# A change to a kernel

A Trainium2 kernel in raw Bass. Each change is traced through the code before it is run; then its result is given, and at the end why.

## The inputs

From the reference program:

~~~python
D_MODEL = 1024
BATCH = 1
SEQ = 512
DEPTH = 1
CHUNK = 64
CONV_WIDTH = 512
CONV_KERNEL = 31
RWKV_WIDTH = 512
RWKV_HEAD = 64
RWKV_HEADS = RWKV_WIDTH // RWKV_HEAD
LORA_W = 64
LORA_A = 64
LORA_G = 128
N_EXPERTS = 64
TOP_K = 8
N_GROUPS = 8
TOPK_GROUPS = 4
D_EXPERT = 256
D_SHARED = 256
ROUTED_SCALE = 2.5
EXPERT_BLOCK = 256
RMS_EPS = 1e-6
LN_EPS = 1e-5
GN_EPS = 64e-5
COL_CONV = 2 * CONV_WIDTH
COL_RWKV = 3 * RWKV_WIDTH + LORA_W + LORA_A + LORA_G
COL_GATE = 2 * D_MODEL
D_IN = COL_CONV + COL_RWKV + COL_GATE
kernel_name = 'hybrid_conv_rwkv7_moe_stream_encoder'
_drawn_inputs = setup_inputs
def setup_inputs(seed: int = 0) -> dict:
    key = jax.random.key(seed)
    keys = jax.random.split(key, 40)
    counter = [0]
    def nk():
        k = keys[counter[0]]
        counter[0] += 1
        return k
    def nrm(shape, scale):
        return jax.random.normal(nk(), shape, jnp.float32) * scale
    def gain(shape):
        return 1.0 + nrm(shape, 0.05)
    L, D, CW, RW = DEPTH, D_MODEL, CONV_WIDTH, RWKV_WIDTH
    return {
        'x': nrm((BATCH, SEQ, D), 1.0),
        'c': nrm((BATCH, D), 1.0),
        'w_ada': nrm((L, D, 6 * D), 0.5 * D ** -0.5),
        'b_ada': nrm((L, 6 * D), 0.02),
        'norm_mix_pre': gain((L, D)),
        'norm_mix_post': gain((L, D)),
        'norm_ffn_pre': gain((L, D)),
        'norm_ffn_post': gain((L, D)),
        'w_in': nrm((L, D, D_IN), D ** -0.5),
        'mu_shift': jax.random.uniform(nk(), (L, COL_RWKV), jnp.float32),
        'conv_w': nrm((L, CONV_KERNEL, CW), CONV_KERNEL ** -0.5),
        'conv_b': nrm((L, CW), 0.02),
        'conv_ln_g': gain((L, CW)),
        'conv_ln_b': nrm((L, CW), 0.02),
        'p_conv': nrm((L, CW, D), CW ** -0.5),
        'w0': nrm((L, RW), 1.0) - 1.5,
        'w2': nrm((L, LORA_W, RW), LORA_W ** -0.5),
        'a0': nrm((L, RW), 0.5),
        'a2': nrm((L, LORA_A, RW), 0.5 * LORA_A ** -0.5),
        'g2': nrm((L, LORA_G, RW), LORA_G ** -0.5),
        'k_k': 0.85 + nrm((L, RW), 0.05),
        'k_a': gain((L, RW)),
        'r_k': nrm((L, RWKV_HEADS, RWKV_HEAD), 0.1),
        'gn_g': gain((L, RW)),
        'gn_b': nrm((L, RW), 0.02),
        'p_rwkv': nrm((L, RW, D), RW ** -0.5),
        'w_o': nrm((L, D, D), D ** -0.5),
        'w_router': nrm((L, D, N_EXPERTS), D ** -0.5),
        'b_router': nrm((L, N_EXPERTS), 0.01),
        'we_gate': nrm((L, N_EXPERTS, D, D_EXPERT), D ** -0.5),
        'we_up': nrm((L, N_EXPERTS, D, D_EXPERT), D ** -0.5),
        'we_down': nrm((L, N_EXPERTS, D_EXPERT, D), D_EXPERT ** -0.5),
        'ws_gate': nrm((L, D, D_SHARED), D ** -0.5),
        'ws_up': nrm((L, D, D_SHARED), D ** -0.5),
        'ws_down': nrm((L, D_SHARED, D), D_SHARED ** -0.5),
    }
def setup_inputs(seed=0):
    import zlib
    import numpy as np
    out = dict(_drawn_inputs(seed))
    spreads = {}
    factors = {'norm_ffn_post': 4.123, 'conv_b': 2.874, 'conv_ln_b': 3.646, 'k_k': 3.247, 'gn_b': 5.184}
    for name, (base, spread) in spreads.items():
        noise = np.random.default_rng([zlib.crc32(name.encode()), seed]).standard_normal(out[name].shape)
        drawn = base * np.exp(spread * noise) if base else spread * noise
        out[name] = __import__('jax').numpy.asarray(drawn.astype(out[name].dtype))
    for name, factor in factors.items():
        out[name] = (out[name] * factor).astype(out[name].dtype)
    return out
~~~

## The kernel

This version passes the check below. Parts that the changes do not touch are left out, as marked.

~~~python
from contextlib import ExitStack
import concourse.bass as bass
from concourse import mybir
F32 = mybir.dt.float32
F32R = mybir.dt.float32r
BF16 = mybir.dt.bfloat16
I32 = mybir.dt.int32
U32 = mybir.dt.uint32
ALU = mybir.AluOpType
ACT = mybir.ActivationFunctionType
AX = mybir.AxisListType
P = 128
D = 1024
# ... lines 14 to 25 left out
NE, NG, PER, TOPK, TOPG = 64, 8, 8, 8, 4
DE = 256
# ... lines 28 to 30 left out
N = 512
class Link:
# ... lines 33 to 38 left out
    def wait(self, count=None):
        self.engine.wait_ge(self.semaphore, self.count if count is None else count)
# ... lines 41 to 43 left out
class Memory:
# ... lines 45 to 50 left out
    def bank(self, name, shape=None):
        return self.stack.enter_context(self.nc.psum_tensor(name, shape or [P, N], F32))
    def sem(self, name):
        self.semaphores.append(self.nc.alloc_semaphore(name=name))
        return self.semaphores[-1]
# ... lines 56 to 68 left out
ADA = 6 * D // N
IN_SLICES = ([(o, N) for o in range(0, COL_CONV, N)]
             + [(COL_CONV + o, N) for o in range(0, 3 * RW, N)]
             + [(COL_CONV + COL_RWKV + o, N) for o in range(0, COL_GATE, N)]
             + [(COL_CONV + 3 * RW, COL_RWKV - 3 * RW)])
RING1 = 3
FIRST = 4
# ... lines 76 to 86 left out
DIRECT = (2, 1, 1, 2)
Z_TILES = [(s, t) for s, (_, w) in enumerate(IN_SLICES) for t in range(w // P)]
NZ_RWKV, NZ_CONV, NZ_GATE = COL_RWKV // P, COL_CONV // P, COL_GATE // P
Z_KINDS = ([("value", i) for i in range(NZ_CONV // 2)] + [("sigmoid", i) for i in range(NZ_CONV // 2)]
# ... lines 91 to 93 left out
def mod_part(keep, i):
    return keep.mod[:, i * N:i * N + N] if i < ADA - 2 else keep.gate2[:, (i - ADA + 2) * N:(i - ADA + 3) * N]
def project(nc, w, keep, mix):
    with ExitStack() as stack:
        m = Memory(nc, stack)
        with ExitStack() as first_use:
            mf = Memory(nc, first_use)
            x = mf.sb("x1", [P, NT, D])
            ring = mf.sb("ring1", [P, RING1, KD, N])
            hT = mf.sb("hT", [P, KD, S])
        h_hi = m.sb("h_hi", [P, KD, S], F32R)
        ring_lo = m.sb("ring_lo", [P, RING1, KD, N], F32R)
        h_lo = m.sb("h_lo", [P, KD, S], F32R)
        acc = mix.acc = m.sb("ada_acc", [P, 2, N])
# ... lines 108 to 115 left out
        wide = m.sb("wide", [P, N])
# ... lines 117 to 168 left out
        def exact(ap):
            return ap.bitcast(F32)
# ... lines 171 to 174 left out
        def _(sp):
            sp.dma_start(x[:, :, :], w["x"][0].rearrange("(t p) d -> p t d", p=P)).then_inc(s_x, 16)
            for item, slot in STREAM:
# ... lines 178 to 184 left out
                if kind == "ada":
                    at, width, source = i * N, N, w["w_ada"][0]
                else:
                    (at, width), source = IN_SLICES[i], w["w_in"][0]
                parts = ((0, PAIR, s_half), (PAIR, N, s_slot[slot])) if item == ("in", 0) else ((0, width, s_slot[slot]),)
# ... lines 190 to 199 left out
                if kind == "ada" and i >= FIRST:
                    if i == FIRST:
                        sp.wait_ge(s_zero, 1)
                    sp.dma_start(wide[0:1, :], w["b_ada"][0:1, i * N:(i + 1) * N]).then_inc(s_brow, 16)
# ... lines 204 to 224 left out
        def _(act):
# ... lines 226 to 228 left out
            act.dma_start(crow[2 * KD:, :], w["b_ada"][0, 0:FIRST * N].rearrange("(r n) -> r n", n=P)).then_inc(s_crow, 16)
# ... lines 230 to 243 left out
            act.activation(mean_sq[:, :], sums[:, :], ACT.Copy, scale=1.0 / D, bias=RMS_EPS).then_inc(s_sq, 1)
            act.wait_ge(s_rstd, 1)
            for t in range(0, NT, 2):
                act.activation(x[:, t, :], x[:, t, :], ACT.Copy, scale=rstd[:, t:t + 1]).then_inc(s_xA, 1)
            for k in range(KD):
                act.wait_ge(s_ht, k + 1)
                act.activation(hT[:, k, :], pt[k % 2][:, :], ACT.Copy).then_inc(s_hA, 1)
            def split(b):
# ... lines 252 to 257 left out
                act.activation(w_hi[:, b % 2, :, :], pair(ring, b), ACT.Copy).then_inc(s_whi, 1)
            def high(k):
                act.activation(h_hi[:, k, :], hT[:, k, :], ACT.Identity, scale=modcol[:, KD + k:KD + k + 1],
                               bias=modcol[:, k:k + 1]).then_inc(s_hhi, 1)
            act.wait_ge(s_colV, 2)
            for k in range(KD // 2):
                high(k)
# ... lines 265 to 270 left out
            for k in range(KD // 2, KD):
                high(k)
            split(1)
            act.wait_ge(s_vec, 2)
            for n, (s, t) in enumerate(Z_TILES):
# ... lines 276 to 278 left out
                if kind == "rwkv":
                    act.activation(mix.zr[:, i, :], z[:, :], ACT.Copy,
                                   scale=keep.one_minus_mu[:, i:i + 1]).then_inc(s_zA, 1)
                elif kind == "value":
                    act.activation(upad[:, i, CK - 1:], z[:, :], ACT.Copy).then_inc(s_zA, 1)
                elif kind == "sigmoid":
# ... lines 285 to 294 left out
        def _(pe):
# ... lines 296 to 298 left out
            def columns_of(i, rows, column, first, last):
                for q in range(N // P):
                    at = i // 2 * (N // P) + q
                    mm = pe.matmul(pm[i % 2][:, at:at + 1], rows[:, q * P:(q + 1) * P], column,
                                   start=(first and i < 2 and q == 0), stop=(last and i >= 2 and q == N // P - 1))
# ... lines 304 to 323 left out
            for k in range(KD):
                if k >= 2:
                    pe.wait_ge(s_hA, k - 1)
                for t in range(NT):
                    last = pe.transpose(pt[k % 2][:, t * P:(t + 1) * P], x[:, t, k * P:(k + 1) * P], keep.ident[:, :])
                last.then_inc(s_ht, 1)
# ... lines 330 to 341 left out
            def first_pair(ks, low):
                for k in ks:
                    if not low:
                        pe.wait_ge(s_hhi, k + 1)
                        pe.wait_ge(s_hlo, k + 1)
                    for n in range(2):
                        cs = slice(n * P, (n + 1) * P)
                        if low:
                            last = pe.matmul(pz[n][:, :], pair(ring_lo, 0)[:, k, cs], h_hi[:, k, :], start=False, stop=(k == KD - 1))
                            if k == KD - 1:
                                last.then_inc(s_z, 1)
# ... lines 353 to 362 left out
            for n, (s, t) in enumerate(Z_TILES):
# ... lines 364 to 374 left out
                for k in range(KD):
                    for i, (weights, h) in enumerate(((w_hi[:, b % 2, k, cs], h_hi), (w_hi[:, b % 2, k, cs], h_lo),
                                                      (w_lo[:, k, cs], h_hi))):
                        last = pe.matmul(pz[n % 3][:, :], weights, h[:, k, :],
                                         start=(k == 0 and i == 0), stop=(k == KD - 1 and i == 2))
                last.then_inc(s_z, 1)
# ... lines 381 to 383 left out
        def _(dve):
# ... lines 385 to 394 left out
            def ada_partial(i):
# ... lines 396 to 402 left out
                first = DIRECT[i] if i < FIRST else 0
                for k in range(first, KD):
                    c_k = keep.silu_c[:, k:k + 1]
                    if i >= FIRST and k == 0:
                        dve.wait_ge(s_brow, 16 * (i - FIRST + 1))
                        last = nc.vector.scalar_tensor_tensor(out=acc[:, i % 2, :], in0=ring[:, slot, k, :], scalar=c_k,
                                                              in1=wide[:, :], op0=ALU.mult, op1=ALU.add)
                    elif k == first:
                        last = nc.vector.tensor_scalar(acc[:, i % 2, :], ring[:, slot, k, :], c_k, None, ALU.mult)
                    else:
                        last = nc.vector.scalar_tensor_tensor(out=acc[:, i % 2, :], in0=ring[:, slot, k, :], scalar=c_k,
                                                              in1=acc[:, i % 2, :], op0=ALU.mult, op1=ALU.add)
                    if i >= FIRST and k == KD // 2 - 1:
                        last.then_inc(s_lateV, 1)
                        dve.wait_ge(s_lateV, i - FIRST + 1)
                        slot_wait(dve, ("ada", i))
                    elif k < KD - 1:
                        link(last)
                    if i == FIRST - 1 and k == first + 2:
                        columns(0)
                last.then_inc(s_ada, 1)
# ... lines 424 to 440 left out
            def h_low(k):
# ... lines 442 to 448 left out
                nc.vector.tensor_tensor(h_lo[:, k, :], hT[:, k, :], exact(h_hi[:, k, :]), ALU.subtract).then_inc(s_hlo, 1)
            def weights_low(b):
                dve.wait_ge(s_whi, b + 1)
                nc.vector.tensor_tensor(pair(ring_lo, b), pair(ring, b), exact(w_hi[:, b % 2, :, :]), ALU.subtract).then_inc(s_wlo, 1)
# ... lines 453 to 473 left out
            def conv_taps(first, end):
                for product in range(first, end):
# ... lines 476 to 486 left out
            for n, (s, t) in enumerate(Z_TILES):
# ... lines 488 to 492 left out
                elif kind == "sigmoid":
# ... lines 494 to 501 left out
                lead = min(2, count)
                conv_taps(made, made + lead)
                if n % 2 and n // 2 + 2 < len(Z_TILES) // 2:
                    weights_low(n // 2 + 2)
                conv_taps(made + lead, made + count)
# ... lines 507 to 510 left out
def rwkv(nc, w, keep, mix):
    with ExitStack() as stack:
# ... lines 513 to 518 left out
        m.sb("loras_and_g2", [P, 2, N])
# ... lines 520 to 526 left out
        before, upto = faded[:, :, :, 0:P], faded[:, :, :, 1:]
# ... lines 528 to 553 left out
        psum = m.bank("all_banks", [P, 8 * N])
# ... lines 555 to 603 left out
        def bank(i):
            return psum[:, i * N:(i + 1) * N]
        def two(i, parts=slice(0, P)):
            return psum[parts, i * N:(i + 2) * N].rearrange("p (h t) -> p h t", h=HEADS)
# ... lines 608 to 676 left out
        def _(act):
# ... lines 678 to 683 left out
            def middle(r):
                act.wait_ge(s_scan, r + 1)
                act.activation(mid[:, r, :], cum[:, r, P // 2 - 1::P], ACT.Copy).then_inc(s_half, 1)
# ... lines 687 to 719 left out
            for r in range(RT_):
                act.wait_ge(s_lora, 2 * RT_ + r + 1)
                act.activation(gate_r[:, r, :], bank(4 + r), ACT.Copy).then_inc(s_loraA, 1)
            for r in range(RT_):
                act.wait_ge(s_rksum, r + 1)
                act.activation(bonus[:, r, :], bank(r), ACT.Copy).then_inc(s_rkA, 1)
# ... lines 726 to 728 left out
            for c in range(NT):
                act.wait_ge(s_T, c + 1)
                for q in range(2):
                    act.activation(ABT[:, c, RT_ * q:RT_ * q + RT_, :], tiles(2 * c + q), ACT.Copy).then_inc(s_TA, 1)
            def take_k(c):
# ... lines 734 to 737 left out
                act.activation(K_tok, bank(2), ACT.Copy).then_inc(s_KA, 1)
            def take_v(c):
# ... lines 740 to 744 left out
                act.activation(filled(Vpad), by_head(3), ACT.Copy).then_inc(s_VA, 1)
            def take_g0(c):
                act.wait_ge(s_G0, c + 1)
                act.wait_ge(s_pair, KINDS * c + 2)
                act.activation(k_[:, :, span(c)], tiles(2), ACT.Copy).then_inc(s_G0A, 1)
            def take_y0(c):
                act.wait_ge(s_Y0, c + 1)
                act.wait_ge(s_bonus, RT_)
                act.activation(v_[:, :, span(c)], tiles(3), ACT.Copy).then_inc(s_Y0A, 1)
            def take_kv(c):
                act.wait_ge(s_KV, c + 1)
                for q in range(2):
                    act.activation(KV[half(q), c, :, :], tiles(2)[half(q), :, half(q)], ACT.Copy).then_inc(s_KVA, 1)
            def take_b(c):
                act.wait_ge(s_B, c + 1)
                act.activation(aB[:, :, span(c)], tiles(3), ACT.Copy).then_inc(s_BA, 1)
            def take_z32(c):
# ... lines 762 to 764 left out
                for rows, cols in BLOCKS32:
                    act.activation(Z[rows, :, cols], two(4, rows)[:, :, cols], ACT.Copy).then_inc(s_z32A, 1)
            def take_x32(c):
                act.wait_ge(s_x32, c + 1)
                for rows, cols in BLOCKS32:
                    act.activation(XS[rows, c, :, cols], two(6, rows)[:, :, cols], ACT.Copy).then_inc(s_x32A, 1)
            def take_xt32(c):
                act.wait_ge(s_xt32, c + 1)
                for cols, rows in BLOCKS32:
                    act.activation(XTS[rows, c, :, cols], two(4, rows)[:, :, cols], ACT.Copy).then_inc(s_xt32A, 1)
            def take_z64(c):
                act.wait_ge(s_z64, c + 1)
                act.activation(Z[HD:P, :, 0:HD], two(6, slice(HD, P))[:, :, 0:HD], ACT.Copy).then_inc(s_z64A, 1)
            def take_xt64(c):
                act.wait_ge(s_xt64, c + 1)
                act.activation(XTS[0:HD, c, :, HD:P], two(4, slice(0, HD))[:, :, HD:P], ACT.Copy).then_inc(s_xt64A, 1)
# ... lines 781 to 794 left out
            for c in range(LAST_C):
# ... lines 796 to 801 left out
                if c == 0:
                    act.wait_ge(s_cm, 1)
                    act.activation(conv_stat, bank(4), ACT.Copy, scale=1.0 / CW).then_inc(s_cmV, 1)
# ... lines 805 to 1039 left out
        def _(dve):
# ... lines 1041 to 1051 left out
            for r in range(RT_):
                dve.wait_ge(s_half, r + 1)
                chunks = cum[:, r, :].rearrange("p (c t) -> p c t", c=NT)
                V.tensor_tensor(chunks, chunks, wide(mid[:, r, :].unsqueeze(2), [P, NT, P]), ALU.subtract).then_inc(s_cc, 1)
# ... lines 1056 to 1163 left out
            def conv_centre(r):
                V.tensor_tensor(co[:, r, :], co[:, r, :], conv_stat, ALU.subtract).then_inc(s_cd, 1)
# ... lines 1166 to 1209 left out
def merge_route(nc, w, keep, mix, moe):
    with ExitStack() as stack:
# ... lines 1212 to 1235 left out
        scores, biased, sel, gated, left, rank = (old(NT, NE) for _ in range(6))
# ... lines 1237 to 1240 left out
        before = old(P)
# ... lines 1242 to 1258 left out
        s_y = m.sem("p3_rwkv_out")
# ... lines 1260 to 1282 left out
        def cols(half):
            return slice(half * N, half * N + N)
        @block.sync
        def _(sp):
# ... lines 1287 to 1292 left out
            sp.wait_ge(s_y, RT_)
# ... lines 1294 to 1329 left out
        def _(act):
# ... lines 1331 to 1341 left out
            def mean(kind, t):
                link(act.activation(mean_sq[:, kind, t:t + 1], sums[:, kind, t, 0:1], ACT.Identity, bias=sums[:, kind, t, 1:2]))
                act.activation(mean_sq[:, kind, t:t + 1], mean_sq[:, kind, t:t + 1], ACT.Copy, scale=1.0 / D,
# ... lines 1345 to 1362 left out
            def take_turned(t):
                act.wait_ge(s_t, 2 * t + 1)
                if t == 0:
                    act.wait_ge(s_y, RT_)
                    act.wait_ge(s_iota, 1)
                act.activation(h2T[:, 0:4, t * P:(t + 1) * P], bank[4][:, :].rearrange("p (k s) -> p k s", k=4),
                               ACT.Copy).then_inc(s_tA, 1)
# ... lines 1370 to 1372 left out
            def sigmoid(t):
# ... lines 1374 to 1388 left out
            sigmoid(0)
            score(NT - 1)
            for t in range(NT):
                if t < NT - 1:
                    sigmoid(t + 1)
# ... lines 1394 to 1396 left out
                act.activation(hT[:, t % 2, :, :], bank[4][:, 0:2 * P].rearrange("p (k s) -> p k s", k=2),
                               ACT.Copy).then_inc(s_htA, 1)
                act.wait_ge(s_dn, t + 1)
                for half in range(2):
                    act.activation(moe.shared[:, t, cols(half)], bank[5 + half][:, :], ACT.Copy).then_inc(s_dnA, 1)
        @block.tensor
        def _(pe):
# ... lines 1404 to 1409 left out
            for j, (p_w, src, s_in, s_ready) in enumerate(((p_conv, co, s_pc, None), (p_rwkv, y, s_pr, s_y))):
# ... lines 1411 to 1475 left out
            def places():
# ... lines 1477 to 1506 left out
            places()
# ... lines 1508 to 1513 left out
        def _(dve):
# ... lines 1515 to 1520 left out
            def gate_product(n):
# ... lines 1522 to 1524 left out
                gated = V.tensor_tensor(gates[:, n, :], gates[:, n, :], bank[5 + n % 3][:, :], ALU.mult)
# ... lines 1526 to 1536 left out
            for r in range(RT_):
# ... lines 1538 to 1542 left out
                V.tensor_tensor(y[:, r, :], y[:, r, :], mix.gate_r[:, r, :], ALU.mult).then_inc(s_y, 1)
# ... lines 1544 to 1576 left out
            def select():
# ... lines 1578 to 1603 left out
                for t in range(NT):
                    link.sign(V.match_replace(out=left[:, t, :], in_to_replace=top8[:, t, :], in_values=biased[:, t, :],
                                              imm_value=-2.0 * BIG))
                link.wait()
                V.tensor_tensor(sel, left, biased, ALU.is_lt).then_inc(s_sel, 1)
            def tabulate():
# ... lines 1610 to 1615 left out
                link.sign(V.tensor_tensor(rank, rank, sel, ALU.subtract))
# ... lines 1617 to 1625 left out
                for j in range(3):
                    link(V.tensor_copy(parts[:, :, :, j], whole))
                    if j < 2:
                        link(V.tensor_tensor(whole, whole, parts[:, :, :, j], ALU.subtract))
            def hidden(t):
# ... lines 1631 to 1647 left out
            hidden(0)
            select()
            hidden(1)
            tabulate()
            dve.wait_ge(s_pos, 1)
            link(V.tensor_scalar(left, sel, -1.0, 4.0 * S, ALU.add, ALU.mult))
            link.sign(V.tensor_tensor(moe.place[:, :, :], left, bank[7][:, 0:NT * NE].rearrange("p (t e) -> p t e", t=NT), ALU.add))
# ... lines 1655 to 1661 left out
            hidden(2)
# ... lines 1663 to 1676 left out
            hidden(3)
            dve.wait_ge(s_blkp, 1)
            V.tensor_copy(moe.blocks[0:1, :, :].rearrange("p a b -> p (a b)"), bank[0][0:1, 0:2 * P]).then_inc(s_done, 1)
def plan_experts(nc, m, w, keep, moe):
    moe.RING = 4
    with ExitStack() as first_use:
        raw = Memory(nc, first_use)
        gate_up = [moe.x1] + [raw.sb(f"gate_up{i}", [P, NT, D]) for i in range(1, moe.RING)]
    low = [moe.low0] + [m.sb(f"gate_up_low{i}", [P, 2, KD, DE], F32R) for i in range(1, moe.RING)]
    moe.gate_up = [t[:, :, :].rearrange("p a d -> p (a d)").rearrange("p (j k n) -> p j k n", j=2, k=KD) for t in gate_up]
    moe.low = low
    order = (2, 1, 0, 3)
    moe.gate_up, moe.low = [moe.gate_up[i] for i in order], [moe.low[i] for i in order]
    down_at = nc.sbuf_base
    moe.down = m.sb("down_ring", [P, moe.RING, 2, D])
    moe.down_low = m.over("down_low", [P, moe.RING, 2, D], F32R, down_at)
    moe.place = m.sb("place", [P, NT, NE])
    moe.parts = m.sb("table_parts", [P, NT, NE, 3, 3], BF16)
    moe.iota = m.sb("iota", [P, S])
    moe.blocks = m.sb("blocks", [1, 2, P], I32)
    moe.n_blocks = m.sb("n_blocks", [1, 1], I32)
    moe.offsets = m.sb("offsets", [P, 2])
    moe.xg = m.sb("xg", [P, 4, D])
    moe.s_gate_up = [m.sem(f"expert_gate_up{i}_in") for i in range(moe.RING)]
    moe.s_down = [m.sem(f"expert_down{i}_in") for i in range(moe.RING)]
    moe.rows = nc.dram_tensor("expert_rows", (S * TOPK, D), F32, kind="Internal").ap()
    halves = [w["we_gate"][0].rearrange("e (p k) n -> e p k n", k=KD), w["we_up"][0].rearrange("e (p k) n -> e p k n", k=KD)]
    last = w["we_down"][0].rearrange("e (p k) n -> e p k n", k=2)
    def of(part, expert):
        return part[expert] if isinstance(expert, int) else part[bass.ds(expert, 1)].rearrange("a p k n -> (a p) k n")
    def load_gate_up(engine, expert, slot):
        for j, part in enumerate(halves):
            engine.dma_start(moe.gate_up[slot][:, j, :, :], of(part, expert)).then_inc(moe.s_gate_up[slot], 16)
    def load_down(engine, expert, slot):
        engine.dma_start(moe.down[:, slot, :, :], of(last, expert)).then_inc(moe.s_down[slot], 16)
    moe.load_gate_up, moe.load_down = load_gate_up, load_down
def experts(nc, w, keep, moe):
    with ExitStack() as stack:
        m = Memory(nc, stack)
        RING = moe.RING
        hot = m.sb("hot", [P, 2, NT, P], BF16)
        column = m.sb("column", [P, 2, NT, 9], BF16)
        number = m.sb("number", [P, 4, 3])
        tokens = m.sb("tokens", [P, 4, 1], U32)
        row_ids = m.sb("row_ids", [P, 4, 1], U32)
        x_hi, x_lo = m.sb("x_hi", [P, 2, KD, P], F32R), m.sb("x_lo", [P, 2, KD, P], F32R)
        w_hi = m.sb("gate_up_high", [P, 2, 2, KD, DE], F32R)
        down_hi = m.sb("down_high", [P, D], F32R)
        sig = m.sb("sig5", [P, DE])
        hid = m.sb("hid", [P, DE])
        hT_hi, hT_lo = m.sb("hT_high", [P, P], F32R), m.sb("hT_low", [P, P], F32R)
        hT_exact = m.sb("hT_exact", [P, P])
        y = m.sb("y5", [P, 2, D])
        carrier = m.sb("carrier", [1, 2])
        px = [m.bank(f"px{i}") for i in range(2)]
        pgu = [m.bank(f"p_gate_up{i}") for i in range(2)]
        py = [m.bank(f"py{i}") for i in range(2)]
        ph, pid = m.bank("ph"), m.bank("pid")
        s_gather, s_scatter = m.sem("p5_gather_may_start"), m.sem("p5_scatter_may_start")
        s_hot = m.sem("p5_one_hot")
        s_hi, s_lo = m.sem("p5_weights_high"), m.sem("p5_weights_low")
        s_id = m.sem("p5_numbers_product")
        s_sum = m.sem("p5_numbers_whole")
        s_num, s_rows = m.sem("p5_token_numbers"), m.sem("p5_row_numbers")
        s_xg = [m.sem(f"p5_gathered{i}") for i in range(4)]
        s_x = m.sem("p5_x_turned")
        s_xhi, s_xlo = m.sem("p5_x_high"), m.sem("p5_x_low")
        s_gu = m.sem("p5_gate_up")
# ... lines 1745 to 1751 stand in the diff
        STEPS = (MAXB + 3) // 4 * 4
        PIECES = 4
        GROUP = 3
        def exact(ap):
            return ap.bitcast(F32)
        def piece(i):
            return slice(i * KD // PIECES, (i + 1) * KD // PIECES)
        def steps(engine, stages, last=None):
            most = max(lead for lead, _ in stages)
            for i in range(-most, 4):
                for lead, code in stages:
                    if i + lead >= 0 and (i >= 0 or i + lead < lead):
                        code(i + lead, i + lead, True)
            with engine.Fori(1, MAIN // 4) as turn:
                for u in range(4):
                    for lead, code in stages:
                        code(4 * turn + (u + lead), u + lead, True)
            count = engine.value_load(moe.n_blocks[0:1, 0:1], min_val=NE, max_val=MAXB)
            with engine.Fori(0, (STEPS - MAIN) // (4 * GROUP)) as group:
                with engine.If(4 * GROUP * group < count - MAIN):
                    with engine.Fori(0, GROUP) as step:
                        turn = group * GROUP + (step + MAIN // 4)
                        with engine.If(4 * turn < count):
                            for u in range(4):
                                for lead, code in stages:
                                    with engine.If(4 * turn + (u + lead) < count):
                                        code(4 * turn + (u + lead), u + lead, False)
                                        if last is not None and lead == 0:
                                            last(4 * turn + u, u)
        def split_of(engine, semaphore, b, i):
            engine.wait_ge(semaphore, PIECES * b + (i + 1))
        def taken(engine, semaphore, b, back):
            if isinstance(b, int) and b < back:
                return
            engine.wait_ge(semaphore, b - back + 1)
        def slot_done(engine, semaphores, b, u, per):
            if isinstance(b, int):
                engine.wait_ge(semaphores[b % 4], per * (b // 4 + 1))
            else:
                engine.wait_ge(semaphores[u % 4], per // 4 * b + (per - per // 4 * (u % 4)))
        def scattered(engine, b, u):
            if isinstance(b, int):
                engine.wait_ge(s_out[b % 2], 16 * (b // 2 + 1))
            else:
                engine.wait_ge(s_out[u % 2], 8 * b + (16 - 8 * (u % 2)))
        def left(engine, b, u):
            if isinstance(b, int) and b < 2:
                return
            scattered(engine, b - 2, u % 2)
        @block.sync
        def _(sp):
            def weights(b, u):
                sp.wait_ge(s_gu, b + (1 - RING))
                moe.load_gate_up(sp, b, u)
                if not (isinstance(b, int) and b == RING):
                    sp.wait_ge(s_y, b - RING)
                moe.load_down(sp, b - 1, (u - 1) % RING)
            sp.wait_ge(s_x, 1)
            for b in range(RING - 1):
                moe.load_down(sp, b, b)
            for u in range(RING):
                weights(RING + u, u)
            with sp.Fori(2, NE // RING) as turn:
                for u in range(RING):
                    weights(RING * turn + u, u)
            sp.wait_ge(s_y, NE - RING)
            moe.load_down(sp, NE - 1, (NE - 1) % RING)
            count = sp.value_load(moe.n_blocks[0:1, 0:1], min_val=NE, max_val=MAXB)
            with sp.Fori(NE // RING, STEPS // RING) as turn:
                with sp.If(RING * turn < count):
                    for u in range(RING):
                        with sp.If(RING * turn + u < count):
                            expert = sp.value_load(moe.blocks[0:1, 0, bass.ds(RING * turn + u, 1)], min_val=0, max_val=NE - 1)
                            sp.wait_ge(s_gu, RING * turn + (u - RING + 1))
                            moe.load_gate_up(sp, expert, u)
                            sp.wait_ge(s_y, RING * turn + (u - RING + 1))
                            moe.load_down(sp, expert, u)
            sp.wait_ge(s_y, count)
            sp.dma_start(moe.x1[:, :, :], keep.x1_dram.rearrange("(t p) d -> p t d", p=P)).then_inc(moe.s_x1, 16)
        @block.gpsimd
        def _(pool):
            last_token, last_row = pool.to_reg(S - 1), pool.to_reg(S * TOPK - 1)
            def carry_wait(semaphore, b, place):
                taken(pool, semaphore, b, 1)
                nc.gpsimd.tensor_tensor(carrier[0:1, place:place + 1], moe.offsets[0:1, 0:1], moe.offsets[0:1, 0:1],
                                        ALU.add).then_inc(semaphore, 1)
            def gather(b, u, first):
                pool.wait_ge(s_num, b + 1)
                taken(pool, s_x, b, 4)
                carry_wait(s_gather, b, 0)
                pool.indirect_dma_start(moe.xg[:, u % 4, :], None, keep.h2_dram,
                                        bass.IndirectOffsetOnAxis(tokens[:, u % 4, 0:1], 0),
# ... lines 1844 to 1854 stand in the diff
                def code(b, u, first):
                    if i == 0:
                        slot_done(act, moe.s_gate_up, b, u, 32)
                        taken(act, s_gu, b, 2)
                    act.activation(w_hi[:, u % 2, :, piece(i), :], moe.gate_up[u % RING][:, :, piece(i), :], ACT.Copy).then_inc(s_hi, 1)
                return code
            def sigmoid(b, u, first):
                act.wait_ge(s_gu, b + 1)
                taken(act, s_hid, b, 1)
                act.activation(sig[:, :], pgu[u % 2][:, 0:DE], ACT.Sigmoid).then_inc(s_sig, 1)
            def x_high(b, u, first):
                act.wait_ge(s_x, b + 1)
                taken(act, s_gu, b, 2)
                for half in range(2):
                    act.activation(x_hi[:, u % 2, 4 * half:4 * half + 4, :], px[half][:, :].rearrange("p (k s) -> p k s", k=4),
                                   ACT.Copy).then_inc(s_xhi, 1)
            def hiddenT(b, u, first):
                act.wait_ge(s_h, b + 1)
                taken(act, s_y, b, 1)
                act.activation(hT_hi[:, :], ph[:, 0:P], ACT.Copy).then_inc(s_hA, 1)
                act.activation(hT_exact[:, :], ph[:, P:2 * P], ACT.Copy).then_inc(s_hA, 1)
            def down_high(b, u, first):
# ... lines 1877 to 1889 stand in the diff
                def code(b, u, first):
                    if part == 0:
                        pe.wait_ge(s_xlo, 2 * b + 2)
                        taken(pe, s_hid, b, 2)
                    for i in range(part * PIECES // 2, (part + 1) * PIECES // 2):
                        split_of(pe, s_hi, b, i)
                        split_of(pe, s_lo, b, i)
                        for k in range(i * KD // PIECES, (i + 1) * KD // PIECES):
                            for n, (x, weights) in enumerate(((x_hi, w_hi[:, u % 2, :, k, :]), (x_lo, w_hi[:, u % 2, :, k, :]),
                                                              (x_hi, moe.low[u % RING][:, :, k, :]))):
                                mm = pe.matmul(pgu[u % 2][:, :], x[:, u % 2, k, :], weights, start=(k == 0 and n == 0),
                                               stop=(k == KD - 1 and n == 2))
                    if part == 1:
                        mm.then_inc(s_gu, 1)
                return code
            def turn_x(b, u, first):
                slot_done(pe, s_xg, b, u, 16)
                if not (isinstance(b, int) and b == 0):
                    pe.wait_ge(s_xlo, 2 * b)
                rows = moe.xg[:, u % 4, :].rearrange("p (d k) -> p k d", k=KD)
                for k in range(KD):
                    mm = pe.transpose(px[k // 4][:, (k % 4) * P:(k % 4 + 1) * P], rows[:, k, :], keep.ident[:, :])
                mm.then_inc(s_x, 1)
            def turn_hidden(b, u, first):
                pe.wait_ge(s_hid, b + 1)
                if not (isinstance(b, int) and b == 0):
                    pe.wait_ge(s_hA, 2 * b)
                taken(pe, s_hV, b, 1)
                rows = hid[:, :].rearrange("p (d k) -> p k d", k=2)
                for k in range(2):
                    mm = pe.transpose(ph[:, k * P:(k + 1) * P], rows[:, k, :], keep.ident[:, :])
                mm.then_inc(s_h, 1)
            def numbers(b, u, first):
                pe.wait_ge(s_hot, b + 1)
                taken(pe, s_num, b, 1)
                for t in range(NT):
                    mm = pe.matmul(pid[:, 0:9], hot[:, u % 2, t, :], column[:, u % 2, t, :], start=(t == 0), stop=(t == NT - 1))
# ... lines 1927 to 1934 stand in the diff
                pe.wait_ge(s_dhi, b + 1)
                for half in range(2):
                    pe.matmul(py[half][:, :], hT_hi[:, :], down_hi[:, half * N:half * N + N], start=False, stop=False)
                pe.wait_ge(s_hV, b + 1)
                for half in range(2):
                    pe.matmul(py[half][:, :], hT_lo[:, :], down_hi[:, half * N:half * N + N], start=False, stop=False)
                pe.wait_ge(s_dlo, b + 1)
                for half in range(2):
                    mm = pe.matmul(py[half][:, :], hT_hi[:, :], moe.down_low[:, u % RING, 0, half * N:half * N + N],
                                   start=False, stop=True)
                mm.then_inc(s_y, 1)
            steps(pe, [(1, gate_up(0)), (0, turn_hidden), (1, gate_up(1)), (2, turn_x), (4, numbers), (0, down)])
        @block.vector
        def _(dve):
            V = nc.vector
            def silu(b, u, first):
                dve.wait_ge(s_sig, b + 1)
                V.scalar_tensor_tensor(out=sig[:, :], in0=pgu[u % 2][:, 0:DE], scalar=number[:, u % 4, 0:1], in1=sig[:, :],
                                       op0=ALU.mult, op1=ALU.mult).then_inc(s_t, 1)
            def hidden(b, u, first):
                dve.wait_ge(s_gu, b + 1)
                dve.wait_ge(s_t, b + 1)
                taken(dve, s_h, b, 1)
                V.tensor_tensor(hid[:, :], sig[:, :], pgu[u % 2][:, DE:2 * DE], ALU.mult).then_inc(s_hid, 1)
            def low(i):
                def code(b, u, first):
                    split_of(dve, s_hi, b, i)
                    V.tensor_tensor(moe.low[u % RING][:, :, piece(i), :], moe.gate_up[u % RING][:, :, piece(i), :],
                                    exact(w_hi[:, u % 2, :, piece(i), :]), ALU.subtract).then_inc(s_lo, 1)
                return code
            def x_low(b, u, first):
                for half in range(2):
                    dve.wait_ge(s_xhi, 2 * b + (half + 1))
                    ks = slice(4 * half, 4 * half + 4)
                    V.tensor_tensor(x_lo[:, u % 2, ks, :], px[half][:, :].rearrange("p (k s) -> p k s", k=4),
                                    exact(x_hi[:, u % 2, ks, :]), ALU.subtract).then_inc(s_xlo, 1)
            def numbers(b, u, first):
                dve.wait_ge(s_id, b + 1)
                taken(dve, s_x, b, 4)
                V.tensor_reduce(number[:, u % 4, :], pid[:, 0:9].rearrange("p (v j) -> p v j", j=3), AX.X, ALU.add).then_inc(s_sum, 1)
                dve.wait_ge(s_sum, b + 1)
                V.tensor_tensor(tokens[:, u % 4, :], number[:, u % 4, 1:2], moe.offsets[:, 0:1], ALU.add).then_inc(s_num, 1)
            def row_numbers(b, u, first):
                dve.wait_ge(s_num, b + 1)
                V.tensor_tensor(row_ids[:, u % 4, :], number[:, u % 4, 2:3], moe.offsets[:, 1:2], ALU.add).then_inc(s_rows, 1)
            def places(b, u, first):
                expert, start = b, 0
                if not first:
                    expert = dve.value_load(moe.blocks[0:1, 0, bass.ds(b, 1)], min_val=0, max_val=NE - 1)
                    start = dve.value_load(moe.blocks[0:1, 1, bass.ds(b, 1)], min_val=0, max_val=S - P)
                taken(dve, s_id, b, 2)
                V.tensor_copy(column[:, u % 2, :, :].unsqueeze(2),
                              moe.parts[:, :, bass.ds(expert, 1), :, :].rearrange("p t e v j -> p t e (v j)"))
                V.tensor_tensor(hot[:, u % 2, :, :], moe.iota[:, bass.ds(start, P)].unsqueeze(1).to_broadcast([P, NT, P]),
                                moe.place[:, :, bass.ds(expert, 1)].to_broadcast([P, NT, P]), ALU.is_equal).then_inc(s_hot, 1)
            def hidden_low(b, u, first):
# ... lines 1991 to 2002 stand in the diff
        H = TOPK // 2
        rows = m.sb("rows6", [P, NT, TOPK, D])
        x1 = moe.x1
        y, scaled = m.sb("y6", [P, NT, D]), m.sb("scaled6", [P, NT, D])
        sq = m.sb("sq6", [P, 2, N])
        first, second = m.sb("first_half6", [P, NT, 2]), m.sb("second_half6", [P, NT])
        whole, rstd = m.sb("whole6", [P, NT]), m.sb("rstd6", [P, NT])
        bank = [m.bank(f"e{i}") for i in range(2 * NT)]
        s_pe_in = [m.sem(f"p6_tensor_rows{t}_in") for t in range(NT + 1)]
        s_dve_in = [m.sem(f"p6_vector_rows{t}_in") for t in range(NT + 1)]
        s_sum = m.sem("p6_tensor_sum")
        s_pair, s_tree = m.sem("p6_pairs"), m.sem("p6_tree")
        s_y, s_gt = m.sem("p6_y"), m.sem("p6_y_gated")
        s_half, s_whole, s_r = m.sem("p6_half_squares"), m.sem("p6_squares"), m.sem("p6_rstd")
        s_o, s_st = m.sem("p6_out"), m.sem("p6_stored")
        s_a = m.sem("p6_scalar_chain")
        block = stack.enter_context(nc.Block())
        expert_rows = moe.rows.rearrange("(t p j) d -> t p j d", p=P, j=TOPK)
        LAST = NT - 1
        def cols(half):
            return slice(half * N, half * N + N)
        @block.sync
        def _(sp):
            for t in range(LAST):
                sp.dma_start(rows[:, t, 0:H, :], expert_rows[t][:, 0:H, :]).then_inc(s_pe_in[t], 16)
                sp.dma_start(rows[:, t, H:TOPK, :], expert_rows[t][:, H:TOPK, :]).then_inc(s_dve_in[t], 16)
            for half in range(2):
                sp.dma_start(rows[:, LAST, 0:H, cols(half)], expert_rows[LAST][:, 0:H, cols(half)]).then_inc(s_pe_in[LAST + half], 16)
                sp.dma_start(rows[:, LAST, H:TOPK, cols(half)],
                             expert_rows[LAST][:, H:TOPK, cols(half)]).then_inc(s_dve_in[LAST + half], 16)
            for t in range(NT):
                for half in range(2):
                    sp.wait_ge(s_o, 2 * t + half + 1)
                    sp.dma_start(out[0, t * P:(t + 1) * P, cols(half)], x1[:, t, cols(half)]).then_inc(s_st, 16)
            sp.wait_ge(s_st, 16 * 2 * NT)
        @block.tensor
        def _(pe):
            for t in range(NT):
                for half in range(2):
                    pe.matmul(bank[2 * t + half][:, :], keep.ident[:, :], moe.shared[:, t, cols(half)], start=True, stop=False)
                    pe.wait_ge(s_pe_in[t + half if t == LAST else t], 16)
                    for j in range(H):
                        mm = pe.matmul(bank[2 * t + half][:, :], keep.ident[:, :], rows[:, t, j, cols(half)],
                                       start=False, stop=(j == H - 1))
                    mm.then_inc(s_sum, 1)
        @block.gpsimd
        def _(pool):
            for t in range(NT):
                pool.wait_ge(s_whole, t + 1)
                pool.tensor_tensor(rstd[:, t:t + 1], whole[:, t:t + 1], keep.power[:, 0:1], ALU.pow).then_inc(s_r, 1)
        @block.scalar
        def _(act):
            link = Link(act, s_a)
            for t in range(NT):
                act.wait_ge(s_y, 2 * t + 1)
                if t:
                    link.wait()
                act.activation(sq[:, 0, :], y[:, t, cols(0)], ACT.Square, accum_out=first[:, t, 0:1]).then_inc(s_half, 1)
                act.wait_ge(s_half, t + 1)
                link.sign(act.activation(first[:, t, 1:2], first[:, t, 0:1], ACT.Copy, bias=D * RMS_EPS))
                act.wait_ge(s_y, 2 * t + 2)
                link(act.activation(sq[:, 1, :], y[:, t, cols(1)], ACT.Square, accum_out=second[:, t:t + 1]))
                act.activation(whole[:, t:t + 1], second[:, t:t + 1], ACT.Identity, bias=first[:, t, 1:2]).then_inc(s_whole, 1)
        @block.vector
        def _(dve):
            V = nc.vector
# ... lines 2069 to 2077 left out
            def add(t, half):
                dve.wait_ge(s_tree, trees[1])
                dve.wait_ge(s_sum, 2 * t + half + 1)
                V.tensor_tensor(y[:, t, cols(half)], rows[:, t, H, cols(half)], bank[2 * t + half][:, :], ALU.add).then_inc(s_y, 1)
            def gated(t, half):
                dve.wait_ge(s_y, 2 * t + half + 1)
# ... lines 2084 to 2147 left out
        moe = Names()
        moe.shared = m.sb("shared", [P, NT, D])
        with ExitStack() as first_use:
            moe.x1 = Memory(nc, first_use).sb("x1_again", [P, NT, D])
        moe.low0 = m.sb("gate_up_low0", [P, 2, KD, DE], F32R)
        moe.s_x1 = m.sem("p6_x1_in")
# ... lines 2154 to 2177 left out
~~~

## The check

Each version is built for the chip and then run in the instruction-level simulator with its race detector on. The run must end, and the outputs must be finite and agree with the reference within bounds. A version can fail by a data race, a semaphore race, a deadlock, NaN or inf, wrong values, a read of memory that it has not written, or a refusal by the build. The simulator fills memory that was never written with NaN and refuses most reads of bytes that still belong to an earlier tile. The race detector takes semaphore waits and drains, with what follows from them, as order. Queue order serves between TensorE's matmuls and transposes, except in the row-tile case below; on another engine it does not order a compute instruction's write after an earlier compute instruction's read, whatever the distance. It also counts as data races, when nothing orders them, two engines on one PSUM bank and 32-partition quadrant, reads included; two matmuls from different row tiles of one tiling mode into one bank and quadrant; and two Pool instructions in which different Q7 cores both read or both write the same 16 partitions, the cores being counted from each operand's start partition. A wait on an engine's compute instruction covers its earlier compute instructions. Most reads of SBUF or PSUM bytes last written under another tensor's name are refused, padding included.

## Change 1, to the kernel above

~~~diff
--- before.py
+++ after.py
@@ -1745,7 +1745,7 @@
         s_sig, s_t, s_hid = m.sem("p5_sigmoid"), m.sem("p5_silu"), m.sem("p5_hidden")
         s_h, s_hA, s_hV = m.sem("p5_hidden_turned"), m.sem("p5_hiddenT"), m.sem("p5_hiddenT_low")
         s_dhi, s_dlo = m.sem("p5_down_high"), m.sem("p5_down_low")
-        s_y, s_yA = m.sem("p5_down"), m.sem("p5_y_by_scalar")
+        s_y, s_yA, s_yV = m.sem("p5_down"), m.sem("p5_y_by_scalar"), m.sem("p5_y_by_vector")
         s_out = [m.sem(f"p5_scattered{i}") for i in range(2)]
         block = stack.enter_context(nc.Block())
         MAIN = NE - 4
@@ -1844,11 +1844,16 @@
                                         bounds_check=last_token, oob_is_err=False).then_inc(s_xg[u % 4], 16)
             def scatter(b, u, first):
                 pool.wait_ge(s_rows, b + 1)
-                pool.wait_ge(s_yA, 2 * b + 2)
+                pool.wait_ge(s_yA, b + 1)
+                pool.wait_ge(s_yV, b + 1)
                 carry_wait(s_scatter, b, 1)
                 pool.indirect_dma_start(moe.rows, bass.IndirectOffsetOnAxis(row_ids[:, u % 4, 0:1], 0), y[:, u % 2, :], None,
                                         bounds_check=last_row, oob_is_err=False).then_inc(s_out[u % 2], 16)
-            steps(pool, [(4, gather), (0, scatter)], lambda b, u: scattered(pool, b, u))
+            def down_low(b, u, first):
+                pool.wait_ge(s_dhi, b + 1)
+                pool.tensor_tensor(moe.down_low[:, u % RING, 0, :], moe.down[:, u % RING, 0, :], exact(down_hi[:, :]),
+                                ALU.subtract).then_inc(s_dlo, 1)
+            steps(pool, [(0, down_low), (4, gather), (0, scatter)], lambda b, u: scattered(pool, b, u))
         @block.scalar
         def _(act):
             def high(i):
@@ -1877,13 +1882,12 @@
                 slot_done(act, moe.s_down, b, u, 16)
                 taken(act, s_y, b, 1)
                 act.activation(down_hi[:, :], moe.down[:, u % RING, 0, :], ACT.Copy).then_inc(s_dhi, 1)
-            def y_copy(b, u, first):
+            def y_half(b, u, first):
                 act.wait_ge(s_y, b + 1)
                 left(act, b, u)
-                for half in range(2):
-                    act.activation(y[:, u % 2, half * N:half * N + N], py[half][:, :], ACT.Copy).then_inc(s_yA, 1)
-            steps(act, [(2, high(0)), (2, high(1)), (0, hiddenT), (0, down_high), (2, high(2)), (1, sigmoid), (2, x_high), (2, high(3)),
-                        (0, y_copy)])
+                act.activation(y[:, u % 2, 0:N], py[0][:, :], ACT.Copy).then_inc(s_yA, 1)
+            steps(act, [(2, high(0)), (0, down_high), (2, high(1)), (0, hiddenT), (2, high(2)), (1, sigmoid), (2, x_high), (2, high(3)),
+                        (0, y_half)])
         @block.tensor
         def _(pe):
             def gate_up(part):
@@ -1927,8 +1931,8 @@
                 mm.then_inc(s_id, 1)
             def down(b, u, first):
                 pe.wait_ge(s_hA, 2 * b + 2)
-                if not (isinstance(b, int) and b == 0):
-                    pe.wait_ge(s_yA, 2 * b)
+                taken(pe, s_yA, b, 1)
+                taken(pe, s_yV, b, 1)
                 slot_done(pe, moe.s_down, b, u, 16)
                 for half in range(2):
                     pe.matmul(py[half][:, :], hT_exact[:, :], moe.down[:, u % RING, 1, half * N:half * N + N], start=True, stop=False)
@@ -1991,12 +1995,12 @@
                 dve.wait_ge(s_hA, 2 * b + 2)
                 taken(dve, s_y, b, 1)
                 V.tensor_tensor(hT_lo[:, :], ph[:, 0:P], exact(hT_hi[:, :]), ALU.subtract).then_inc(s_hV, 1)
-            def down_low(b, u, first):
-                dve.wait_ge(s_dhi, b + 1)
-                V.tensor_tensor(moe.down_low[:, u % RING, 0, :], moe.down[:, u % RING, 0, :], exact(down_hi[:, :]),
-                                ALU.subtract).then_inc(s_dlo, 1)
-            steps(dve, [(2, low(0)), (2, low(1)), (4, places), (0, hidden_low), (0, down_low), (1, silu), (2, x_low), (1, hidden),
-                        (4, numbers), (1, row_numbers), (2, low(2)), (2, low(3))])
+            def y_half(b, u, first):
+                dve.wait_ge(s_y, b + 1)
+                left(dve, b, u)
+                V.tensor_copy(y[:, u % 2, N:2 * N], py[1][:, :]).then_inc(s_yV, 1)
+            steps(dve, [(2, low(0)), (2, low(1)), (4, places), (0, hidden_low), (1, silu), (2, x_low), (1, hidden),
+                        (4, numbers), (1, row_numbers), (2, low(2)), (2, low(3)), (0, y_half)])
 def combine(nc, w, keep, moe, out):
     with ExitStack() as stack:
         m = Memory(nc, stack)
~~~

### Trace

1. The diff by hunk.
- Hunk 1: adds semaphore `s_yV`.
- Hunk 2: `scatter` waits `s_yA >= b + 1` and `s_yV >= b + 1` instead of `s_yA >= 2 * b + 2`. `down_low` becomes the first Pool stage, lead 0: waits `s_dhi`, reads `moe.down` and `down_hi`, writes `moe.down_low`, increments `s_dlo`.
- Hunk 3: ScalarE `y_half` copies only `py[0]` into `y[:, u % 2, 0:N]`, one increment of `s_yA`. `down_high` moves ahead of `high(1)` and `hiddenT`.
- Hunk 4: PE `down` waits `taken(pe, s_yA, b, 1)` and `taken(pe, s_yV, b, 1)`.
- Hunk 5: VectorE loses `down_low` and gains a last stage `y_half`: `py[1]` into `y[:, u % 2, N:2 * N]`, increments `s_yV`.

2. Space and legality. No tile or bank is added, only one semaphore. The Pool subtract has three SBUF operands, all `[P, D]` from partition 0, none in PSUM. Both inputs are read as F32. The output `moe.down_low` is F32R; whether the build accepts an F32R output from Pool, the Trainium skill does not say. VectorE's copy has one PSUM input, fp32, and `y` is fp32 SBUF.

3. Counts of `s_yA` and `s_yV`. Each rises by 1 per block. `taken(pe, s_yA, b, 1)` returns at b = 0 and otherwise waits `>= b`: b = 1 needs 1, b = 30 needs 30, the last block needs count − 1. That is the copy of block b − 1, so the `start=True` matmul of block b follows both reads of `py`. `scatter` at b = 0 needs 1 and 1, at b = 63 needs 64 and 64. Each semaphore has one incrementing engine in block order, so no other increment can meet these values.

4. PSUM banks. `py[0]` and `py[1]` are separate `m.bank` tensors of 512 fp32, a full bank each. ScalarE reads one and VectorE the other, both behind `s_y >= b + 1`, which rides on the last matmul of `down`. The Trainium skill, "PSUM — Partial Sum Buffer", states that matmuls complete in program order and that pairs on different banks run clean. No conflict here.

5. Reuse of `y` by VectorE. Can the copy overwrite a slot still being scattered? `left(dve, b, u)` waits for scatter b − 2. At b = 2: `s_out[0] >= 16 * (0 + 1)` = 16. At b = 6, u = 2: `scattered(engine, 4, 0)` gives 8·4 + 16 = 48, the scatters of 0, 2 and 4. At b = 7, u = 3: 8·5 + 8 = 48 on `s_out[1]`, scatters 1, 3 and 5. The two halves of `y` are disjoint columns. Scatter b issues only after `y_half(b)`, hence after scatter b − 2 landed, so one DMA is in flight per semaphore.

6. Pool reads `moe.down` slot b % 4 and `down_hi`. `pool.wait_ge(s_dhi, b + 1)` follows ScalarE's copy, which follows `slot_done(act, moe.s_down, b, u, 16)`. The next overwrite of `down_hi` is `down_high(b + 1)`, behind `s_y >= b + 1`. That increment follows `pe.wait_ge(s_dlo, b + 1)`, the completion of the Pool subtract. The reload of the slot for block b + 4 waits `s_y >= b + 1` in `weights`, the same chain.

7. Bytes and names. `moe.down_low` lies over `moe.down` at `down_at` with the same shape, so the subtract rewrites plane 0 of the slot in place. The DMA wrote it as `down_ring`, Pool reads it under that name and writes it as `down_low`, and PE reads it as `down_low` after `s_dlo`. Plane 1 is untouched and read as `moe.down`. ScalarE's read of plane 0 is complete by `s_dhi`, before the write. PE's earlier read of that plane, block b − 4, precedes the reload.

8. Neighbours on Pool. The check counts a race for Pool instructions that nothing orders and whose different cores both read or both write the same 16 partitions. The other Pool compute instruction is in `carry_wait`, on `carrier[0:1]` and `moe.offsets[0:1]`, partition 0, core 0. `down_low` starts every operand at partition 0, so core k always serves partitions 16k to 16k + 15. `down_low(b)` and `down_low(b + 1)` both read `down_hi` with the same mapping, and are ordered anyway through `s_dlo`, `s_y`, `s_dhi`. The Trainium skill, "GPSIMD Engine Reference", warns about reading partitions another core wrote; that does not arise.

9. Waits removed from VectorE: `s_dhi >= b + 1`. Did a later stage lean on it? It implied `s_y >= b` and the landing of the down slot. `hidden_low(b)`, earlier in the same step, has `taken(dve, s_y, b, 1)`, and no remaining VectorE stage touches `moe.down` or `down_hi`. Nothing is lost.

10. ScalarE reorder. `down_high(b)` carries its own waits, `slot_done` and `taken(act, s_y, b, 1)`. `hiddenT(b)` carries `s_h`, and `s_y >= b`. `hidden_low` reads `ph` behind `s_hA >= 2 * b + 2`, unchanged. Each semaphore still counts in block order.

11. Deadlock in the prologue. Steps i < 0 run only stages with `i + lead >= 0`, so `down_low` starts at i = 0. Pool issues gathers 0 to 3 first. `down_low(0)` needs `down_high(0)`, which needs `load_down(0)`, behind `s_x >= 1`, from `turn_x(0)` and gather 0. On ScalarE, `down_high(0)` follows `high(0)` of block 2, which needs `s_gu >= 1`; `gate_up(1)` of block 0 runs in PE step −1 from earlier-step work. All reachable.

12. Deadlock in steady step b. Pool order: `down_low(b)`, `gather(b + 4)`, `scatter(b)`. `down_low(b)` needs `s_y >= b`, `s_gu >= b + 1` and the load of slot b, all from PE step b − 1 or earlier. PE `down(b)` needs `s_dlo >= b + 1`; Pool reaches it after `gather(b + 3)` and `scatter(b − 1)`, which need `s_num >= b + 4`, `s_rows >= b`, `s_yA >= b`, `s_yV >= b`, all from step b − 1 or earlier. VectorE `y_half(b)` needs `down(b)`, whose VectorE input `hidden_low(b)` stands earlier in that queue. VectorE `numbers(b + 4)` needs PE `numbers(b + 4)`, placed before `down(b)`. PE `turn_x(b + 2)` needs gather b + 2, issued in Pool step b − 2. Every wait points to an earlier step or an earlier stage; no cycle forms.

13. The tail. From MAIN = 60, each stage runs under `4 * turn + (u + lead) < count`, and all three new stages have lead 0, so they run for the same blocks. `last` is called after every lead-0 stage, and Pool now has two. After `down_low(b)` the code runs `scattered(pool, 4 * turn + u, u)`, before `scatter(b)` is issued.

14. That wait in numbers. count is at least 64, so turn 15, u = 0, b = 60 always runs. The wait is `s_out[0] >= 8 * 60 + 16` = 496, 31 scatters: blocks 0, 2, …, 60. Issued so far on `s_out[0]` are blocks 0 to 58, 30 scatters, 480. The only instruction that adds the last 16 is `scatter(60)`, later in Pool's own stream. The wait can never be met. Step 12 holds only for blocks below 60.

15. Weighing. Steps 3 to 12 close every race suspicion in blocks 0 to 59. A refusal of the F32R Pool output is possible but unsupported by any printed line. The self-wait on `s_out[0]` at block 60 is certain on every schedule and input; ScalarE and VectorE then stop at `left` for block 62, and `down(61)` starves on `s_dlo`. The forecast is a deadlock.

Verdict before the run: it deadlocks (chance of passing: 2 in 100).

### Result

The version deadlocked.

~~~text
DeadlockException: Deadlock detected!
simulate(): machine quiescent with 9 timeline(s) still parked — deadlock:
  Core 0: PL waits for an instruction of its own.
  The program has branches, so an instruction said to be still to come may never run.
  Core 0: PL is stuck at I-4892 (UnconditionalBranch, just after kernel.py:1854): p5_scattered0 (Sem226) is 480 and must be >= 496. PL I-4918 (DMACopy, kernel.py:1850) would add 16, but comes 14 instructions after this wait, on the same engine; 1 more instruction would add to it.
  Core 0: SP is stuck at I-4630 (DMACopy, kernel.py:1711): p5_down (Sem223) is 61 and must be >= 62. PE I-6594 (Matmult, kernel.py:1947) adds 1 on each pass of its loop, and PE is stuck in that loop at I-6725; 3 more instructions would add to it.
  Core 0: PE is stuck at I-6725 (Matmult, kernel.py:1947): p5_down_low (Sem222) is 61 and must be >= 62. PL I-4886 (TensorTensor, kernel.py:1854) adds 1 on each pass of its loop, and PL is stuck in that loop at I-4892; 3 more instructions would add to it.
  Core 0: DVE is stuck at I-8551 (FusedRegOps, just before kernel.py:2001): p5_down (Sem223) is 61 and must be >= 62. PE I-6594 (Matmult, kernel.py:1947) adds 1 on each pass of its loop, and PE is stuck in that loop at I-6725; 3 more instructions would add to it.
  Core 0: ACT is stuck at I-8462 (FusedRegOps, just before kernel.py:1888): p5_down (Sem223) is 61 and must be >= 62. PE I-6594 (Matmult, kernel.py:1947) adds
~~~

## Trying a fix

Steps 13 and 14 found this fault: PL parks just after kernel.py:1854, `p5_scattered0` at 480 against 496, the missing 16 being the DMACopy of kernel.py:1850 behind it. A repair must call `last` once per block, after `scatter`, Pool's final stage.

~~~diff
--- before.py
+++ after.py
@@ -1777,5 +1777,5 @@
                                     with engine.If(4 * turn + (u + lead) < count):
                                         code(4 * turn + (u + lead), u + lead, False)
-                                        if last is not None and lead == 0:
+                                        if last is not None and code is stages[-1][1]:
                                             last(4 * turn + u, u)
         def split_of(engine, semaphore, b, i):
~~~

At block 60 `scatter` now issues before `scattered` waits for 496, so its own 16 meets the count, and block 61 likewise on `s_out[1]`. Only Pool passes `last`, and its final stage is `scatter`, with lead 0, so the block number stays right. The remaining risk is a race that the deadlock hid, in the in-place Pool subtract or the split copy of `y`; the chains through `s_dhi`, `s_dlo`, `s_y` and `left` appear to close both. Chance of passing: 91 in 100.

The patched version passed the check.

The run confirms that the wait now follows its DMA and that the Pool subtract and the split copy of `y` pass the check; the patched version was not run on a chip. It cures the fault and gives up nothing of the change. The tail keeps its one wait per block. The cause's "must call `last` once per block" is too strict: to remove the deadlock it is enough that no call precedes that block's `scatter`. No other printed place needs mending.

## Why change 1 failed

The rule comes from the code: the hook of `steps` was keyed on a lead of 0, while its wait belongs to one stage. Before the change Pool's list was `[(4, gather), (0, scatter)]`, so only the stage that issues the DMA matched. A chip would hang too (not run): each engine runs its own instruction stream, and no other engine increments `s_out[0]`.

The trace in hindsight. The real cause was reached. Steps 13 and 14 decided it, and their numbers recount exactly.

Step 15 is false in "ScalarE and VectorE then stop at `left` for block 62". They stop one block earlier: both wait for `p5_down` 62 at 61, which is the wait `s_y >= b + 1` of `y_half` at block 61. The remark on `down(61)` and `s_dlo` matches the message.

The doubt of steps 2 and 15 on the F32R Pool output is settled for the build: the version was built and ran. The patched version keeps the Pool `down_low` and the split copies, and the check accepts them, which agrees with steps 3 to 10. Step 7 inferred `m.over` from its call, since its definition is left out.

To carry over. When a stage is added to a list that a helper such as `steps` walks, check every hook the helper keys on a stage property like `lead == 0`, and run the tail loop by hand to see that a wait on the engine's own DMA still comes after that DMA.
